# A change to a kernel

A Trainium2 kernel in raw Bass. Each change is traced through the code before it is run; then its result is given, and at the end why.

## The inputs

From the reference program:

~~~python
D_MODEL = 1024
BATCH = 1
SEQ = 256
DEPTH = 1
POOL_WIDTH = D_MODEL // 2
POOL_WINDOWS = (2, 4, 8, 16)
N_POOL_GROUPS = len(POOL_WINDOWS)
POOL_GROUP = POOL_WIDTH // N_POOL_GROUPS
N_HEADS = 8
HEAD_DIM = 64
ATTN_WIDTH = N_HEADS * HEAD_DIM
MOBA_BLOCK = 256
MOBA_TOPK = 3
Q_CHUNK = 32
D_FF = 4 * D_MODEL
N_BRANCHES = 2
IN_WIDTH = POOL_WIDTH + 3 * ATTN_WIDTH + N_BRANCHES * D_MODEL
EPS = 1e-6
NEG = -1e30
DEPTH_2 = 2
MIX_WIDTH = D_MODEL
CONV_WIDTH = MIX_WIDTH // 2
ATT_WIDTH = MIX_WIDTH - CONV_WIDTH
N_ATT_HEADS = ATT_WIDTH // HEAD_DIM
N_CONV_GROUPS = CONV_WIDTH // HEAD_DIM
CONV_K = 3
N_MEM = 256
N_XHEADS = 4
XHEAD_DIM = D_MODEL // N_XHEADS
D_FF_2 = 2816
Q_BLOCK = 128
IN_COLS = 3 * CONV_WIDTH + 3 * ATT_WIDTH + N_ATT_HEADS
SPLITS = [CONV_WIDTH, 2 * CONV_WIDTH, 3 * CONV_WIDTH,
          3 * CONV_WIDTH + ATT_WIDTH, 3 * CONV_WIDTH + 2 * ATT_WIDTH,
          3 * CONV_WIDTH + 3 * ATT_WIDTH]
_drawn_inputs = setup_inputs
def setup_inputs(seed=0):
    out = dict(first_inputs(seed))
    for name, value in second_inputs(seed + 1).items():
        if name != "x":
            out[name + "_2"] = value
    return out
def setup_inputs(seed=0):
    import zlib
    import numpy as np
    out = dict(_drawn_inputs(seed))
    spreads = {}
    factors = {'b_gate': 8.0,
     'pool_scale': 2.986,
     'norm_mix_post': 2.843,
     'norm_mlp_pre': 3.272,
     'norm_mlp_post': 3.352,
     'g_xattn_2': 7.108,
     'g_mem_2': 4.807}
    for name, (base, spread) in spreads.items():
        noise = np.random.default_rng([zlib.crc32(name.encode()), seed]).standard_normal(out[name].shape)
        drawn = base * np.exp(spread * noise) if base else spread * noise
        out[name] = __import__('jax').numpy.asarray(drawn.astype(out[name].dtype))
    for name, factor in factors.items():
        out[name] = (out[name] * factor).astype(out[name].dtype)
    return out
~~~

## The kernel

This version passes the check below. Parts that the changes do not touch are left out, as marked.

~~~python
from contextlib import ExitStack
import numpy as np
import concourse.bass as bass
from concourse import mybir
F32 = mybir.dt.float32
F32R = mybir.dt.float32r
ALU = mybir.AluOpType
ACT = mybir.ActivationFunctionType
AX = mybir.AxisListType
P = 128
D = 1024
S = 256
TOK = S // P
KT = D // P
BT = KT // 2
HEADS, DH = 8, 64
# ... lines 17 to 24 left out
F_STEP, F_LOW = 64, 32
WARM_X, WARM_FIRST, WARM_NORM = 3, 3, 7
UNIT = 2048
RING = 3
TRI = 3 * P
# ... lines 30 to 37 left out
TOTAL = B1_UNITS + LAYERS * LAYER
AHEAD = TOTAL + 2
assert LAYER % RING == 0 and MID % RING == 0 and FFN % RING == 0
# ... lines 41 to 59 stand in the diff
    def __init__(self, sem, names):
        self.sem, self.names, self.at = sem, names, 0
        assert len(set(names)) == len(names), names
    def upto(self, name, layer=0):
        return layer * len(self.names) + self.names.index(name) + 1
    def one(self, name):
        assert self.names[self.at] == name, (self.names[self.at], name)
        self.at += 1
        return 1
    def closed(self):
        assert self.at == len(self.names), self.names[self.at:]
def program(nc, x, mem, stream, cols, consts, sel, poolmat, poolw, gate_bias, post_gain, final_gain, out):
    with ExitStack() as ctx:
# ... lines 73 to 83 left out
        sT_hi, sT_lo = sb("sT_hi", [P, 8, S], F32R), sb("sT_lo", [P, 8, S], F32R)
        cst = sb("cst", [P, P + TRI + TRI + S])
        ident = cst[:, 0:P]
        negdist = cst[:, P:P + TRI]
        mask = cst[:, P + TRI:P + 2 * TRI]
        upto = cst[:, P + 2 * TRI:P + 2 * TRI + S]
        sel_r = sb("sel_r", [P, HEADS, P], F32R)
        ones = sb("ones", [P, 2])
        consts2 = sb("consts2", [P, 4, 2])
        colsA = sb("colsA", [P, C_B1 + LAYERS * L_COLS])
        colsL = sb("colsL", [P, L_COLS])
        gfin = sb("gfin", [P, D])
        scratch = sb("scratch", [P, D])
        stat = sb("stat", [P, 6, 6])
        soft = sb("soft", [P, 2, 16])
        inv_row = sb("inv_row", [P, S])
        inv_sq, inv_mem = sb("inv_sq", [P, S]), sb("inv_mem", [P, S])
        part = sb("part", [P, 4])
        xmax = sb("xmax", [P, 2, 8])
        rinv = sb("rinv", [P, 16])
        bcol = sb("bcol", [P, 1])
        bpick = sb("bpick", [P, HEADS])
        nlf = sb("nlf", [P, TOK, P])
        cT = sb("cT", [P, S], F32R)
        qk_tok = sb("qk_tok", [P, 2, TOK, 512])
        v_tok = sb("v_tok", [P, TOK, 512])
        qkT = sb("qkT", [P, 2, 4, S])
        Pb = sb("Pb", [P, 4, 512])
        PTb = sb("PTb", [P, 4, 512])
# ... lines 113 to 116 left out
        kTx = sb("kTx", [P, KT, S])
        Vx = sb("Vx", [P, TOK, D])
# ... lines 119 to 131 stand in the diff
        gates[0] = kTx[:, 0:4, :].rearrange("p k n -> p (k n)").rearrange("p (t n) -> p t n", t=TOK)
        gates[1] = kTx[:, 4:8, :].rearrange("p k n -> p (k n)").rearrange("p (t n) -> p t n", t=TOK)
# ... lines 134 to 137 left out
        yT = PTb[:, 2:4, :].rearrange("p a n -> p (a n)").rearrange("p (c n) -> p c n", c=4)
# ... lines 139 to 149 left out
        ps = ctx.enter_context(nc.psum_tensor("ps", [P, 8, 512], F32))
# ... lines 151 to 177 left out
        b_pe, b_act, b_dve = Steps(sem("b_pe"), B1_PE), Steps(sem("b_act"), B1_ACT), Steps(sem("b_dve"), B1_DVE)
        l_pe, l_act, l_dve = Steps(sem("l_pe"), L_PE), Steps(sem("l_act"), L_ACT), Steps(sem("l_dve"), L_DVE)
        ST_X, ST_MEM, ST_WOUT, ST_NORM1, ST_MLP, ST_LAYER = range(6)
# ... lines 181 to 187 stand in the diff
            return l * NST + (ST_LAYER + i)
        def rs(tile, t):
            return stat[:, tile, 4 + t:5 + t]
        def res_of(l, i):
            return l * PER_LAYER_RES + (8 + 4 * i + 4)
        def turns_before(l, i):
            return l * PER_LAYER_TURN + (3 + i) * BT
        def quarter_of(l, i, q):
            return l * PER_LAYER_QUARTERS + (12 + 3 * i + q + 1)
        def sums_of(l, i):
            return l * PER_LAYER_SUMS + (14 + 2 * i + 2)
# ... lines 199 to 204 left out
        def two_banks(b):
            return ps[:, b:b + 2, :].rearrange("p b (k n) -> p (b k) n", k=2)
# ... lines 207 to 218 left out
        def _(sp):
            def load(r3, c):
                if not (isinstance(r3, int) and 3 * r3 + c < RING):
                    sp.wait_ge(unit_lo, upto_unit(r3, c - RING))
                if isinstance(r3, int):
                    src = stream[(3 * r3 + c) % TOTAL]
                else:
                    src = stream[bass.ds(r3 * RING + c, 1)].rearrange("a p n -> p (a n)")
# ... lines 227 to 256 left out
        def _(pe):
            def mm(bank_ap, lh, rh, start, stop):
                return nc.tensor.matmul(bank_ap, lh, rh, start=start, stop=stop)
# ... lines 260 to 336 left out
                def one(k, f):
                    kk = 4 * part + k
                    if kk == 0:
                        hi_passes(k, f)
                        return mm(out(f), wh[:, k, tile(f)], xT_lo[:, kk, :], False, False)
                    mm(out(f), wh[:, k, tile(f)], xT_lo[:, kk, :], False, False)
                    return hi_passes(k, f)
# ... lines 344 to 366 left out
            def merged(r3, c, part, b, tiles=None, half_sem=None, between=None):
# ... lines 368 to 396 left out
                else:
                    if tiles is not None:
                        pe.wait_ge(turn_lo, tiles + BT)
# ... lines 400 to 412 left out
            def turn(src, banks, wait=None):
                for k in range(KT):
                    if wait is not None:
                        wait(k)
                    for t in range(TOK):
                        last = nc.tensor.transpose(ps[:, banks[k // 2], (k % 2) * S + t * P:(k % 2) * S + (t + 1) * P],
# ... lines 419 to 430 stand in the diff
                        rows = slice(e * DH, e * DH + DH)
                        last = mm(ps[:, 4 + e, o0:o0 + nk], qT[rows, hp, t * P:(t + 1) * P], kT[rows, hp, 0:nk],
# ... lines 433 to 438 left out
            def prob_turn(hp):
                for e in range(2):
                    for b in range(3):
                        last = nc.tensor.transpose(ps[:, 4 + e, b * P:(b + 1) * P],
# ... lines 443 to 455 stand in the diff
            pe.wait_ge(set_ready, 2)
            warm(WARM_X)
            pe.wait_ge(ident_in, 16)
            turn(res, N, wait=lambda k: pe.wait_ge(x_in[k // 4], 16))
# ... lines 460 to 464 left out
            pe.wait_ge(b_act.sem, b_act.upto("p"))
            pe.wait_ge(pool_in, 48)
            for g in range(4):
                o = ps[:, 6 + g // 2, (g % 2) * S:(g % 2) * S + S]
                pm = pmat if g < 2 else pmat2
                o0 = (g % 2) * TRI
                mm(o, p_tok[:, 0, g * P:(g + 1) * P], pm[:, o0:o0 + S], True, False)
                last = mm(o[:, P:S], p_tok[:, 1, g * P:(g + 1) * P], pm[:, o0 + S:o0 + TRI], False, True)
            last.then_inc(b_pe.sem, b_pe.one("pool_mean"))
            flipped(0, 3, 1, B)
            flipped(0, 4, 0, A)
            pe.wait_ge(b_dve.sem, BB("yT"))
            for g in range(4):
                last = mm(ps[:, 4 + g // 2, (g % 2) * S:(g % 2) * S + S], pw[:, g, :], yT[:, g, :], True, True)
            last.then_inc(b_pe.sem, b_pe.one("pool_mix"))
            flipped(0, 5, 1, A)
            pe.wait_ge(b_dve.sem, BB("qT"))
            wide(0, 6, 0, B)
            wide(0, 7, 1, B)
            for i in range(8):
                hp = i // 2
                if i == 2:
                    pe.wait_ge(b_act.sem, b_act.upto("v"))
                if i == 0:
                    pe.wait_ge(b_dve.sem, BB("kT"))
                if i in (4, 6):
                    pe.wait_ge(b_dve.sem, BB(f"gate{hp - 2}"))
                wide(0, 8 + i, i % 2, (A, B)[hp % 2])
                if i % 2 == 0:
                    if hp:
                        pe.wait_ge(b_dve.sem, BB(f"PT{hp - 1}"))
# ... lines 496 to 512 stand in the diff
            for i in range(4):
                tall(0, 20 + i, 2 * i, 4, i == 0, i == 3, xT_hi, xT_lo, tiles=BT)
            warm(WARM_NORM)
            turn(res, U, wait=lambda k: pe.wait_ge(res_ready, 2 if k < 4 else 4))
# ... lines 517 to 531 left out
            c0 = B1_UNITS - B1_MLP
# ... lines 533 to 546 left out
            with pe.Fori(0, LAYERS) as l:
# ... lines 548 to 579 left out
                def wait_act(n):
                    pe.wait_ge(l_act.sem, l_act.upto(n, l))
                def wait_dve(n):
                    pe.wait_ge(l_dve.sem, l_dve.upto(n, l))
# ... lines 584 to 586 left out
                turn(res, N, wait=lambda k: pe.wait_ge(res_ready, res_of(l, 0) - (2 if k < 4 else 0)))
# ... lines 588 to 599 left out
                wait_dve("qT")
                wide(L3, m0 + 5, 0, A)
                wide(L3, m0 + 6, 1, A)
                wait_dve("kT")
                flipped(L3, m0 + 7, 0, B)
                flipped(L3, m0 + 8, 1, B)
                wait_dve("cT")
# ... lines 607 to 613 stand in the diff
                values(0).then_inc(l_pe.sem, l_pe.one("PV0"))
# ... lines 615 to 621 stand in the diff
                values(1).then_inc(l_pe.sem, l_pe.one("PV1"))
# ... lines 623 to 660 stand in the diff
                wait_act("V1")
                tall(L3, m0 + 23, 4, 0, True, False, sT_hi, sT_lo)
                tall(L3, m0 + 24, 6, 0, False, True, sT_hi, sT_lo)
                turn(res, N, wait=lambda k: pe.wait_ge(res_ready, res_of(l, 1) - (2 if k < 4 else 0)))
# ... lines 665 to 669 left out
                flipped(L3, m0 + 28, 1, B, half_sem=l_pe.sem)
                def x_scores(h):
                    if h == 0:
                        wait_act("xqT0")
# ... lines 674 to 716 left out
        def _(act):
            copy, square, exp = ACT.Copy, ACT.Square, ACT.Exp
# ... lines 719 to 723 left out
            def turn_round(before, banks, gain):
                for b in range(BT):
                    act.wait_ge(turn_T, before + b + 1)
                    if gain is None:
                        last = nc.scalar.activation(xT_hi[:, 2 * b:2 * b + 2, :], tiles_of(banks[b]), copy)
                    else:
                        for k in (2 * b, 2 * b + 1):
                            last = nc.scalar.activation(xT_hi[:, k, :], tiles_of(banks[b])[:, k % 2, :], copy,
                                                        scale=gain[:, k:k + 1])
                    last.then_inc(turn_hi, 1)
            def squares(src, tile, before):
                for t in range(TOK):
                    if t or not isinstance(before, int) or before:
                        act.wait_ge(sums, before + t)
                    ap = src(t)
                    out_ = scratch[:, 0:ap.free_size()]
                    if len(ap.shape) == 3:
                        out_ = out_.rearrange("p (a n) -> p a n", a=ap.shape[1])
                    nc.scalar.activation(out_, ap, square, accum_out=stat[:, tile, t:t + 1]).then_inc(sums, 1)
# ... lines 743 to 751 left out
            def probs(hp):
                for e in range(2):
                    h = 2 * hp + e
                    for t, (o0, nk) in enumerate(((0, P), (P, S))):
                        pr = Pb[:, 2 * (hp % 2) + e, o0:o0 + nk]
# ... lines 757 to 762 stand in the diff
                act.wait_ge(unit_used, upto_unit(r3, c))
            def projected(banks, dst, tile):
                for t in range(TOK):
                    last = nc.scalar.activation(dst(t), ps[:, banks[t], :], copy, scale=rs(tile, t))
# ... lines 767 to 769 left out
            def wait_pe1(n):
                act.wait_ge(b_pe.sem, b_pe.upto(n))
            def wait_dve1(n):
                act.wait_ge(b_dve.sem, b_dve.upto(n))
            def did1(ins, n):
                ins.then_inc(b_act.sem, b_act.one(n))
            act.wait_ge(set_ready, 1)
            nc.scalar.activation(scratch[:, 0:2], ones[:], copy).then_inc(table_ready, 1)
# ... lines 778 to 797 left out
            nc.scalar.activation(sel_r[:], sel_in, copy).then_inc(sel_ready, 1)
            wait_pe1("pool_mix")
            for g in range(4):
                last = nc.scalar.activation(sT_hi[:, g, :], ps[:, 4 + g // 2, (g % 2) * S:(g % 2) * S + S], copy,
                                            scale=colsA[:, C_PSCALE + g:C_PSCALE + g + 1])
# ... lines 803 to 806 left out
            used(0, 7)
            did1(projected(B, lambda t: v_tok[:, t, :], T_FFN), "v")
# ... lines 809 to 822 stand in the diff
            round_unit(0, 21)
            turn_round(BT, (0, 1, 2, 3), None)
# ... lines 825 to 830 left out
            c0 = B1_UNITS - B1_MLP
            round_unit(0, c0 + 2)
            squares(res_t, T_FFN, 8)
            def sq_round(jr, j, tile):
                act.wait_ge(sq_ready, jr + j + 1)
                nc.scalar.activation(sT_hi[:, tile:tile + 4, :], sq, copy).then_inc(sq_hi, 1)
# ... lines 837 to 873 left out
            with act.Fori(0, LAYERS) as l:
                L3 = l * (LAYER // 3)
                def wait_pe(n):
                    act.wait_ge(l_pe.sem, l_pe.upto(n, l))
                def wait_dve(n):
                    act.wait_ge(l_dve.sem, l_dve.upto(n, l))
                def did(ins, n):
                    ins.then_inc(l_act.sem, l_act.one(n))
                def ffn(which, base):
                    fb = l * (2 * FB)
                    f0 = which * FB
                    if which == 0:
                        act.wait_ge(cols_ready, l + 1)
# ... lines 887 to 893 stand in the diff
                    def hid_round(jr, j, k0=0):
                        act.wait_ge(hid_ready, fb + jr + (f0 + j + 1))
                        nc.scalar.activation(sT_hi[:, k0:k0 + 2, :], hid, copy).then_inc(hid_hi, 1)
                    def gate_crossing(jr, j, b=0):
# ... lines 898 to 900 left out
                        nc.scalar.activation(gate_cross, cross_of(b), copy).then_inc(gate_crossed, 1)
                    def up_crossing(r3, c, jr, j, b=0):
# ... lines 903 to 905 left out
                        nc.scalar.activation(up_cross, cross_of(b + 2), copy).then_inc(up_crossed, 1)
# ... lines 907 to 948 left out
                nc.scalar.activation(forget_cols(w_hi, m0 + 4)[:, :, 0:HEADS], forget_raw(m0 + 4), copy).then_inc(unit_hi, 1)
# ... lines 950 to 952 left out
                wait_dve("fabs")
                did(nc.scalar.activation(f_exp[0:HEADS], f_abs[0:HEADS], exp, scale=-1.0), "fexp")
                act.wait_ge(l_act.sem, l_act.upto("fexp", l))
# ... lines 956 to 960 left out
                wait_dve("cum")
                did(nc.scalar.activation(cT[0:HEADS, :], f_cum[0:HEADS], copy), "cT_hi")
                unit(10)
# ... lines 964 to 984 stand in the diff
                wait_dve("y")
                for c in range(4):
                    last = nc.scalar.activation(sT_hi[:, c, :], accT[:, c, :], copy, scale=colsL[:, L_CONV + c:L_CONV + c + 1])
# ... lines 988 to 999 stand in the diff
                used(L3, m0 + 20)
                did(projected(B, lambda t: Vx[:, t, 512:1024], T_MEM), "V1")
                for i in range(23, 27):
# ... lines 1003 to 1009 stand in the diff
                unit(29)
                unit(30)
                act.wait_ge(rstd, rstd_done(in_layer(l, ST_XAT)))
                for h in range(XH):
                    wait_dve(f"xneg{h}")
                    for t in range(TOK):
                        last = nc.scalar.activation(Pb[:, h, t * S:(t + 1) * S], ps[:, h, t * S:(t + 1) * S], exp,
                                                    scale=rs(T_XAT, t), bias=xmax[:, 1, 2 * h + t:2 * h + t + 1],
# ... lines 1018 to 1035 left out
        def _(dve):
            sub, mul, add, mx = ALU.subtract, ALU.mult, ALU.add, ALU.max
# ... lines 1038 to 1042 left out
            def rest(dst, src, hi, gain=None):
                if gain is None:
                    return nc.vector.tensor_tensor(dst, src, hi.bitcast(F32), sub)
                return stt(out=dst, in0=src, scalar=gain, in1=hi.bitcast(F32), op0=mul, op1=sub)
            def turn_rest(before, banks, gain):
                for b in range(BT):
                    dve.wait_ge(turn_hi, before + b + 1)
                    if gain is None:
                        last = rest(xT_lo[:, 2 * b:2 * b + 2, :], tiles_of(banks[b]), xT_hi[:, 2 * b:2 * b + 2, :])
                    else:
                        for k in (2 * b, 2 * b + 1):
                            last = rest(xT_lo[:, k, :], tiles_of(banks[b])[:, k % 2, :], xT_hi[:, k, :], gain[:, k:k + 1])
                    last.then_inc(turn_lo, 1)
# ... lines 1056 to 1061 left out
            def maxima(hp, bias):
                for e in range(2):
                    h = 2 * hp + e
                    for t, (o0, nk) in enumerate(((0, P), (P, S))):
                        last = nc.vector.tensor_tensor_reduce(
                            out=Pb[:, 2 * (hp % 2) + e, o0:o0 + nk], in0=ps[:, 4 + e, o0:o0 + nk],
                            in1=bias(e)[:, o0:o0 + nk], scale=-1.0, scalar=BIG, op0=add, op1=ALU.min,
                            accum_out=soft[:, 0, 8 * t + h:8 * t + h + 1])
                return last
            def pair(ap, hp):
# ... lines 1072 to 1086 stand in the diff
            def wait_act1(n):
                dve.wait_ge(b_act.sem, b_act.upto(n))
            def wait_own1(n):
                dve.wait_ge(b_dve.sem, b_dve.upto(n))
            def did1(ins, n):
                ins.then_inc(b_dve.sem, b_dve.one(n))
# ... lines 1093 to 1114 left out
            did1(nc.vector.tensor_copy(yT, two_banks(6)), "yT")
# ... lines 1116 to 1118 left out
            wait_act1("ypT_hi")
# ... lines 1120 to 1124 left out
            did1(nc.vector.tensor_tensor(kT, two_banks(0), over(inv_row, 4), mul), "kT")
            rest_unit(0, 8)
            rest_unit(0, 9)
            rest_unit(0, 10)
# ... lines 1129 to 1138 stand in the diff
                    dve.wait_ge(sums, 4)
                for t in range(TOK):
                    last = stt(out=gates[hp][:, t, :], in0=ps[:, (A, B)[hp % 2][t], :], scalar=rs(T_FFN, t),
                               in1=gbias[:, hp * 512:(hp + 1) * 512], op0=mul, op1=add)
# ... lines 1143 to 1156 stand in the diff
            for half in range(2):
                for t in range(TOK):
# ... lines 1159 to 1193 left out
            c0 = B1_UNITS - B1_MLP
# ... lines 1195 to 1246 left out
            with dve.Fori(0, LAYERS) as l:
                L3 = l * (LAYER // 3)
                def wait_pe(n):
                    dve.wait_ge(l_pe.sem, l_pe.upto(n, l))
                def wait_act(n):
                    dve.wait_ge(l_act.sem, l_act.upto(n, l))
                def wait_own(n):
                    dve.wait_ge(l_dve.sem, l_dve.upto(n, l))
                def did(ins, n):
                    ins.then_inc(l_dve.sem, l_dve.one(n))
# ... lines 1257 to 1325 left out
                did(nc.vector.tensor_tensor(inv_sq[:], inv_row[:], inv_row[:], mul), "inv_sq")
# ... lines 1327 to 1332 left out
                did(nc.vector.tensor_tensor_reduce(out=bpick[:], in0=ident[:, 0:HEADS], in1=colsL[:, L_BF:L_BF + HEADS],
                                                   scale=1.0, scalar=0.0, op0=mul, op1=add, accum_out=bcol[:]), "bcol")
                unit(5)
                used(L3, m0 + 3)
                did(nc.vector.tensor_tensor(kT, two_banks(2), over(inv_row, 4), mul), "kT")
                unit(6)
                used(L3, m0 + 4)
                lo, hi = slice(F_LOW, F_LOW + HEADS), slice(0, HEADS)
                did(nc.vector.tensor_tensor(f_lo[hi], ps[lo, 4, 0:S], inv_row[lo, :], mul), "f_lo")
                did(nc.vector.tensor_tensor(f_hi[hi], ps[hi, 4, 0:S], inv_row[hi, :], mul), "f_hi")
# ... lines 1343 to 1347 left out
                wait_act("fln")
                did(stt(out=f_neg[hi], in0=f_all[hi], scalar=0.0, in1=f_ln[hi], op0=ALU.min, op1=sub, reverse1=True), "logf")
                wait_own("logf")
# ... lines 1351 to 1354 left out
                wait_act("cT_hi")
                did(nc.vector.tensor_tensor(cT[lo, :], f_cum[hi], cT[hi, :].bitcast(F32), sub), "cT")
# ... lines 1357 to 1359 left out
                wait_pe("S0")
                did(nc.vector.memset(uT[:, :, 0:2], 0.0), "pad")
                did(masked(0), "soft0")
# ... lines 1363 to 1368 stand in the diff
                wait_act("zc")
                wait_own("inv_sq")
                did(nc.vector.tensor_tensor(zcT, zcT, over(inv_sq, 4), mul), "zcs")
# ... lines 1372 to 1392 stand in the diff
                        w = colsL[:, L_WCONV + 4 * tap + c:L_WCONV + 4 * tap + c + 1]
                        src = uT[:, c, tap:tap + S]
                        if tap == 0:
                            last = nc.vector.tensor_scalar(accT[:, c, :], src, w, None, mul)
                        else:
                            last = stt(out=accT[:, c, :], in0=src, scalar=w, in1=accT[:, c, :], op0=mul, op1=add)
# ... lines 1399 to 1404 stand in the diff
                wait_own("u")
# ... lines 1406 to 1414 stand in the diff
                did(nc.vector.tensor_tensor(zbT, zbT, over(inv_row, 4), mul), "zbs")
                wait_own("cv0")
# ... lines 1417 to 1422 stand in the diff
                did(conv(2), "cv2")
                wait_own("cv2")
                did(nc.vector.tensor_tensor(accT[:, :, :], accT[:, :, :], zbT, mul), "y")
                unit(18)
                wait_act("yc_hi")
                wait_own("y")
# ... lines 1429 to 1454 stand in the diff
                used(L3, m0 + 22)
                for half in range(2):
# ... lines 1457 to 1460 left out
                wait_own("resconv")
# ... lines 1462 to 1467 left out
                did(nc.vector.tensor_scalar(xqT[:, 4:6, :], tiles_of(2), XDH ** -0.5, None, mul), "xqT1")
                used(L3, m0 + 28)
                did(nc.vector.tensor_scalar(xqT[:, 6:8, :], tiles_of(3), XDH ** -0.5, None, mul), "xqT2")
# ... lines 1471 to 1478 left out
                def x_norm(h):
# ... lines 1480 to 1482 left out
                    for t in range(TOK):
                        pr = Pb[:, h, t * S:(t + 1) * S]
# ... lines 1485 to 1513 left out
        def _(pool):
# ... lines 1515 to 1532 left out
            for hp in range(PAIRS):
                if hp == 1:
                    pool.wait_ge(b_pe.sem, b_pe.upto("pool_mean"))
                if hp >= 2:
                    pool.wait_ge(b_dve.sem, b_dve.upto(f"soft{hp - 2}"))
# ... lines 1538 to 1541 left out
            for i, n_sums, tile in ((ST_WOUT, 8, T_MIX), (ST_NORM1, 10, T_FFN), (ST_MLP, 14, T_MIX)):
                pool.wait_ge(sums, n_sums)
                if i != ST_NORM1:
                    nc.gpsimd.tensor_tensor(stat[:, T_MIX, 0:2], part[:, 0:2], part[:, 2:4], ALU.add).then_inc(part_sum, 1)
                    pool.wait_ge(part_sum, 1 if i == ST_WOUT else 2)
                statistic(i, tile, D)
            pool.wait_ge(cols_in, 16)
            with pool.Fori(0, LAYERS) as l:
# ... lines 1550 to 1556 stand in the diff
                        pool.wait_ge(sums, sums_of(l, n_sum))
                    statistic(in_layer(l, i), tile, width)
            pool.wait_ge(sums, sums_of(LAYERS, 0))
# ... lines 1560 to 1601 left out
def _constants():
# ... lines 1603 to 1608 left out
    upto = ok.T[0:P, :].astype(np.float32)
# ... lines 1610 to 1651 left out
~~~

## The check

Each version is built for the chip and then run in the instruction-level simulator with its race detector on. The run must end, and the outputs must be finite and agree with the reference within bounds. A version can fail by a data race, a semaphore race, a deadlock, NaN or inf, wrong values, a read of memory that it has not written, or a refusal by the build. The simulator fills memory that was never written with NaN and refuses most reads of bytes that still belong to an earlier tile.

## Change 1, to the kernel above

~~~diff
--- before.py
+++ after.py
@@ -41,19 +41,22 @@
 C_MIXPRE, C_MLPPRE, C_PSCALE, C_B1 = 0, 8, 16, 20
 L_FFN1, L_MIX, L_MEM, L_XAT, L_FFN2, L_CONV, L_ATT, L_WCONV, L_BF, L_COLS = 0, 8, 16, 24, 32, 40, 44, 48, 60, 68
 B1_PE = ["pool_mean", "pool_mix", "S0", "PT0", "PV0", "S1", "PT1", "PV1", "S2", "PT2",
-         "PV2", "S3", "PT3", "PV3", "To"]
-B1_ACT = ["p", "ypT_hi", "v", "exp0", "exp1", "exp2", "exp3",
-          "sig0", "sig1", "sig2", "sig3", "oT_hi"]
-B1_DVE = ["yT", "qT", "ypT_lo", "kT", "soft0", "gate0", "rinv0", "PT0", "O0", "soft1", "gate1", "rinv1", "PT1",
-          "O1", "soft2", "gate2", "rinv2", "PT2", "O2", "soft3", "gate3", "rinv3", "PT3", "O3", "oT_lo",
+         "PV2", "S3", "PT3", "PV3"]
+B1_ACT = ["p", "ypT_hi", "v", "exp0", "oT_hi0", "exp1", "oT_hi1", "exp2", "oT_hi2", "exp3",
+          "sig0", "sig1", "sig2", "sig3", "oT_hi3"]
+B1_DVE = ["yT", "qT", "ypT_lo", "kT", "soft0", "gate0", "rinv0", "pn0", "PT0", "soft1", "oT_lo0", "gate1", "rinv1", "pn1", "PT1",
+          "soft2", "oT_lo1", "gate2", "rinv2", "pn2", "PT2", "soft3", "oT_lo2", "gate3", "rinv3", "pn3", "PT3", "oT_lo3",
           "m1", "m2q0", "m2q1", "mh0", "m2q2", "m2q3", "mh1", "postmix", "postmlp"]
-L_PE = ["S0", "PT0", "PV0", "S1", "PT1", "PV1", "S2", "PT2", "PV2", "S3", "PT3", "PV3", "To", "ssq",
+L_PE = ["S0", "PT0", "PV0", "S1", "PT1", "PV1", "S2", "PT2", "PV2", "S3", "PT3", "PV3", "ssq",
         "XQ2", "SX0", "SX1", "SX2", "PX0", "SX3", "PX1", "PX2", "PX3"]
-L_ACT = ["fexp", "fln", "v", "cT_hi", "zc", "exp0", "exp1", "zb", "exp2", "exp3", "yc_hi", "ysq",
-         "oT_hi", "V1", "xqT0", "xexp0", "xexp1", "xexp2", "xexp3", "PX2", "PX3"]
-L_DVE = ["inv_sq", "qT", "bcol", "kT", "f_lo", "f_hi", "f", "fabs", "logf", "cum", "cT", "pad", "soft0", "rinv0", "PT0", "zcs", "u", "O0", "soft1",
-         "rinv1", "PT1", "O1", "soft2", "rinv2", "PT2", "cv0", "KT0", "O2", "soft3", "zbs", "cv1", "rinv3", "PT3",
-         "cv2", "y", "ycT_lo", "O3", "KT1", "oT_lo", "ysum", "V0", "ssq", "resconv", "xqT1", "xqT2",
+L_ACT = ["fexp", "fln", "v", "cT_hi", "zc", "exp0", "oT_hi0", "osq0", "exp1", "zb", "oT_hi1", "osq1", "exp2",
+         "oT_hi2", "osq2", "exp3", "yc_hi", "ysq",
+         "oT_hi3", "osq3", "V1", "xqT0", "xexp0", "xexp1", "xexp2", "xexp3", "PX2", "PX3"]
+L_DVE = ["inv_sq", "qT", "bcol", "kT", "f_lo", "f_hi", "f", "fabs", "logf", "cum", "cT", "pad", "soft0", "rinv0", "pn0", "PT0",
+         "zcs", "u", "oT_lo0", "soft1",
+         "rinv1", "pn1", "PT1", "oT_lo1", "soft2", "rinv2", "pn2", "PT2", "cv0", "KT0", "oT_lo2", "soft3", "zbs", "cv1", "rinv3",
+         "pn3", "PT3",
+         "cv2", "y", "ycT_lo", "KT1", "oT_lo3", "ysum", "osum", "V0", "ssq", "resconv", "xqT1", "xqT2",
          "xm0", "xneg0", "xm1", "xneg1", "xr0", "xn0", "xm2", "xneg2", "xr1", "xn1", "PX0", "xm3", "xneg3", "xr2", "xn2", "PX1",
          "xr3", "xn3"]
 class Steps:
@@ -119,13 +122,13 @@
         q_tok, k_tok = qk_tok[:, 0], qk_tok[:, 1]
         qT, kT = qkT[:, 0], qkT[:, 1]
         zcT = cu[:, 0].rearrange("p t n -> p (t n)").rearrange("p (c n) -> p c n", c=4)
-        ysum = zcT[:, 0, :]
+        ysum, osum = zcT[:, 0, :], zcT[:, 1, :]
         zbT = zb_tok[:, :, :].rearrange("p t n -> p (t n)").rearrange("p (c n) -> p c n", c=4)
         xqT = qkT[:, :, :, :].rearrange("p a k n -> p (a k) n")
         mem_tok = kTx[:, :, :].rearrange("p k n -> p (k n)").rearrange("p (t n) -> p t n", t=TOK)
         f_lo, f_hi, f_all, f_abs, f_exp, f_ln, f_neg, f_cum = (
             PTb[:, i // 2, (i % 2) * S:(i % 2) * S + S] for i in range(8))
-        o_tok, ysq = q_tok, k_tok.rearrange("p t n -> p (t n)").rearrange("p (c n) -> p c n", c=4)
+        osq, ysq = (a.rearrange("p t n -> p (t n)").rearrange("p (c n) -> p c n", c=4) for a in (q_tok, k_tok))
         gate_sum, gate_act, up_sum, hid = (tiles2(Pb[:, i, :]) for i in range(4))
         gate_scaled, gate_cross, up_cross = (tiles2(PTb[:, i, :]) for i in range(3))
         gates = [None] * 4
@@ -181,7 +184,7 @@
         ST_FFN1, ST_MIX, ST_ATT, ST_CONV, ST_XAT, ST_FFN2, NST = range(7)
         T_FFN, T_MEM, T_MIX, T_CONV, T_ATT, T_XAT = range(6)
         SQ_TILE = (0, 0, 4)
-        PER_LAYER_RES, PER_LAYER_TURN, PER_LAYER_QUARTERS, PER_LAYER_SUMS = 16, 6 * BT, 15, 10
+        PER_LAYER_RES, PER_LAYER_TURN, PER_LAYER_QUARTERS, PER_LAYER_SUMS = 16, 6 * BT, 15, 8
         def rstd_done(i):
             return 3 * i + 3
         def in_layer(l, i):
@@ -419,12 +422,6 @@
                                                    src[:, t, k * P:(k + 1) * P], ident)
                     if k % 2 == 1:
                         last.then_inc(turn_T, 1)
-            def turn_half(src, banks, k0):
-                for k in range(4):
-                    for t in range(TOK):
-                        last = nc.tensor.transpose(ps[:, banks[k // 2], (k % 2) * S + t * P:(k % 2) * S + (t + 1) * P],
-                                                   src[:, t, (k0 + k) * P:(k0 + k + 1) * P], ident)
-                return last
             def scores(hp, forget):
                 for t, (o0, nk) in enumerate(((0, P), (P, S))):
                     for e in range(2):
@@ -443,13 +440,11 @@
                                                    Pb[:, 2 * (hp % 2) + e, b * P:(b + 1) * P], ident)
                 return last
             def values(hp):
-                for e in range(2):
-                    h = 2 * hp + e
-                    pt = PTb[:, 2 * (hp % 2) + e, :]
-                    c0 = TRI + e * DH
-                    mm(ps[:, 4, c0:c0 + DH], pt[:, 0:P], v_tok[:, 0, h * DH:(h + 1) * DH], True, True)
-                    mm(ps[:, 5, c0:c0 + DH], pt[:, P:2 * P], v_tok[:, 0, h * DH:(h + 1) * DH], True, False)
-                    last = mm(ps[:, 5, c0:c0 + DH], pt[:, 2 * P:3 * P], v_tok[:, 1, h * DH:(h + 1) * DH], False, True)
+                for t, (q0, p0, p1) in enumerate(((0, 0, S), (P, S, TRI))):
+                    for e in range(2):
+                        h = 2 * hp + e
+                        last = mm(ps[e * DH:(e + 1) * DH, 7, q0:S], v_tok[:, t, h * DH:(h + 1) * DH],
+                                  PTb[:, 2 * (hp % 2) + e, p0:p1], t == 0, t == 1)
                 return last
             A, B, N, U = (0, 1), (2, 3), (4, 5, 6, 7), (0, 1, 2, 3)
             BB = lambda n: b_dve.upto(n)
@@ -496,17 +491,15 @@
                         values(hp - 1).then_inc(b_pe.sem, b_pe.one(f"PV{hp - 1}"))
                     scores(hp, False).then_inc(b_pe.sem, b_pe.one(f"S{hp}"))
                 else:
-                    pe.wait_ge(b_act.sem, b_act.upto(f"exp{hp}"))
+                    pe.wait_ge(b_dve.sem, BB(f"pn{hp}"))
                     prob_turn(hp).then_inc(b_pe.sem, b_pe.one(f"PT{hp}"))
             pe.wait_ge(b_dve.sem, BB("gate3"))
             def values3():
                 pe.wait_ge(b_dve.sem, BB("PT3"))
                 values(3).then_inc(b_pe.sem, b_pe.one("PV3"))
             tall(0, 16, 0, 0, True, False, sT_hi, sT_lo, between=values3)
-            pe.wait_ge(b_dve.sem, BB("O3"))
-            turn_half(o_tok, (6, 7), 0).then_inc(b_pe.sem, b_pe.one("To"))
             tall(0, 17, 2, 0, False, True, sT_hi, sT_lo)
-            pe.wait_ge(b_dve.sem, BB("oT_lo"))
+            pe.wait_ge(b_dve.sem, BB("oT_lo3"))
             tall(0, 18, 4, 4, True, False, sT_hi, sT_lo)
             tall(0, 19, 6, 4, False, True, sT_hi, sT_lo)
             turn(m_tok, (0, 1, 2, 3), wait=lambda k: pe.wait_ge(b_dve.sem, BB("mh0" if k < 4 else "mh1")))
@@ -607,7 +600,7 @@
                 scores(0, True).then_inc(l_pe.sem, l_pe.one("S0"))
                 wait_act("v")
                 flipped(L3, m0 + 9, 0, A)
-                wait_act("exp0")
+                wait_dve("pn0")
                 prob_turn(0).then_inc(l_pe.sem, l_pe.one("PT0"))
                 flipped(L3, m0 + 10, 1, A)
                 wait_dve("PT0")
@@ -615,7 +608,7 @@
                 scores(1, True).then_inc(l_pe.sem, l_pe.one("S1"))
                 wait_act("zc")
                 flipped(L3, m0 + 11, 0, B)
-                wait_act("exp1")
+                wait_dve("pn1")
                 prob_turn(1).then_inc(l_pe.sem, l_pe.one("PT1"))
                 flipped(L3, m0 + 12, 1, B)
                 wait_dve("PT1")
@@ -623,38 +616,40 @@
                 scores(2, True).then_inc(l_pe.sem, l_pe.one("S2"))
                 pe.wait_ge(mem_in, l * 16 + 32)
                 def mem_wait(k):
-                    if k == 4:
+                    if k == 2:
                         wait_act("zb")
-                turn(mem_tok, (6, 7, 2, 3), wait=mem_wait)
+                    elif k == 6:
+                        wait_dve("oT_lo1")
+                turn(mem_tok, (6, 2, 3, 7), wait=mem_wait)
                 tl = turns_before(l, 2)
                 wait_dve("u")
                 flipped(L3, m0 + 13, 0, A, tiles=tl)
-                wait_act("exp2")
+                wait_dve("pn2")
                 prob_turn(2).then_inc(l_pe.sem, l_pe.one("PT2"))
                 flipped(L3, m0 + 14, 1, A, tiles=tl)
                 wait_dve("PT2")
                 values(2).then_inc(l_pe.sem, l_pe.one("PV2"))
                 scores(3, True).then_inc(l_pe.sem, l_pe.one("S3"))
                 flipped(L3, m0 + 15, 0, B)
-                wait_act("exp3")
+                wait_dve("pn3")
                 prob_turn(3).then_inc(l_pe.sem, l_pe.one("PT3"))
                 flipped(L3, m0 + 16, 1, B)
                 wait_dve("PT3")
                 values(3).then_inc(l_pe.sem, l_pe.one("PV3"))
                 wait_dve("KT0")
                 wide(L3, m0 + 17, 0, A)
-                wait_dve("O3")
-                turn_half(o_tok, (4, 5), 0).then_inc(l_pe.sem, l_pe.one("To"))
                 wide(L3, m0 + 18, 1, A)
                 wait_dve("KT1")
                 wide(L3, m0 + 19, 0, B)
                 wide(L3, m0 + 20, 1, B)
                 wait_dve("V0")
-                for t in range(TOK):
-                    last = mm(ps[:, 0, 2 * t:2 * t + 2], ysum[:, t * P:(t + 1) * P], ones[:, 0:2], True, True)
+                for i, row in enumerate((ysum, osum)):
+                    for t in range(TOK):
+                        c = 4 * i + 2 * t
+                        last = mm(ps[:, 0, c:c + 2], row[:, t * P:(t + 1) * P], ones[:, 0:2], True, True)
                 last.then_inc(l_pe.sem, l_pe.one("ssq"))
                 wait_dve("ycT_lo")
-                wait_dve("oT_lo")
+                wait_dve("oT_lo3")
                 tall(L3, m0 + 21, 0, 4, True, False, sT_hi, sT_lo)
                 tall(L3, m0 + 22, 2, 4, False, True, sT_hi, sT_lo)
                 wait_dve("ssq")
@@ -757,6 +752,9 @@
                         last = nc.scalar.activation(pr, pr, exp, scale=-1.0, bias=soft[:, 0, 8 * t + h:8 * t + h + 1],
                                                     accum_out=soft[:, 1, 8 * t + h:8 * t + h + 1])
                 return last
+            def turned_values(hp, gain):
+                return nc.scalar.activation(sT_hi[:, 4 + hp, :], ps[:, 7, 0:S], copy,
+                                            scale=1.0 if gain is None else gain[:, hp:hp + 1])
             A, B, N, U = (0, 1), (2, 3), (4, 5, 6, 7), (0, 1, 2, 3)
             res_t = lambda t: res[:, t, :]
             def used(r3, c):
@@ -809,14 +807,17 @@
             round_unit(0, 10)
             for hp in range(PAIRS):
                 round_unit(0, 11 + 2 * hp)
+                if hp:
+                    wait_pe1(f"PV{hp - 1}")
+                    did1(turned_values(hp - 1, None), f"oT_hi{hp - 1}")
                 wait_dve1(f"soft{hp}")
                 did1(probs(hp), f"exp{hp}")
                 round_unit(0, 12 + 2 * hp)
             for i in range(4):
                 wait_dve1(f"gate{i}")
                 did1(nc.scalar.activation(gates[i], gates[i], ACT.Sigmoid), f"sig{i}")
-            wait_pe1("To")
-            did1(nc.scalar.activation(sT_hi[:, 4:8, :], ps[:, 6:8, :].rearrange("p b (k n) -> p (b k) n", k=2), copy), "oT_hi")
+            wait_pe1("PV3")
+            did1(turned_values(3, None), "oT_hi3")
             act.dma_start(gpost, post_gain).then_inc(gpost_in, 16)
             round_unit(0, 19)
             round_unit(0, 20)
@@ -887,7 +888,7 @@
                     g = colsL[:, (L_FFN1, L_FFN2)[which]:][:, 0:KT]
                     turn_round(turns_before(l, 0 if which == 0 else 5), U, g)
                     round_unit(L3, base + 2)
-                    squares(res_t, T_FFN, sums_of(l, (0, 4)[which]) - 2)
+                    squares(res_t, T_FFN, sums_of(l, (0, 3)[which]) - 2)
                     def gate(jr, j):
                         act.wait_ge(gate_by_rms, fb + jr + (f0 + j + 1))
                         nc.scalar.activation(gate_act, gate_scaled, ACT.Silu).then_inc(gate_silu, 1)
@@ -964,21 +965,28 @@
                 used(L3, m0 + 8)
                 did(nc.scalar.activation(zcT, two_banks(2), copy), "zc")
                 unit(11)
+                def values_in(hp):
+                    wait_pe(f"PV{hp}")
+                    did(turned_values(hp, colsL[:, L_ATT:L_ATT + 4]), f"oT_hi{hp}")
+                    did(nc.scalar.activation(osq[:, hp, :], ps[:, 7, 0:S], square), f"osq{hp}")
                 wait_dve("soft0")
                 did(probs(0), "exp0")
                 unit(12)
                 unit(13)
+                values_in(0)
                 wait_dve("soft1")
                 did(probs(1), "exp1")
                 unit(14)
                 used(L3, m0 + 12)
                 did(nc.scalar.activation(zbT, two_banks(2), copy), "zb")
-                turn_round(turns_before(l, 2), (6, 7, 2, 3), colsL[:, L_MEM:L_MEM + KT])
+                values_in(1)
+                turn_round(turns_before(l, 2), (6, 2, 3, 7), colsL[:, L_MEM:L_MEM + KT])
                 wait_dve("soft2")
                 did(probs(2), "exp2")
                 unit(15)
                 unit(16)
                 unit(17)
+                values_in(2)
                 wait_dve("soft3")
                 did(probs(3), "exp3")
                 unit(18)
@@ -988,12 +996,7 @@
                 did(last, "yc_hi")
                 did(nc.scalar.activation(ysq, accT[:, :, :], square), "ysq")
                 unit(19)
-                wait_pe("To")
-                for c in range(4):
-                    last = nc.scalar.activation(sT_hi[:, 4 + c, :], ps[:, 4 + c // 2, (c % 2) * S:(c % 2) * S + S], copy,
-                                                scale=colsL[:, L_ATT + c:L_ATT + c + 1])
-                did(last, "oT_hi")
-                squares(lambda t: o_tok[:, t, :], T_ATT, sums_of(l, 2) - 2)
+                values_in(3)
                 unit(20)
                 unit(21)
                 unit(22)
@@ -1003,7 +1006,7 @@
                     unit(i)
                 turn_round(turns_before(l, 3), N, colsL[:, L_XAT:L_XAT + KT])
                 unit(27)
-                squares(res_t, T_XAT, sums_of(l, 3) - 2)
+                squares(res_t, T_XAT, sums_of(l, 2) - 2)
                 unit(28)
                 used(L3, m0 + 26)
                 did(nc.scalar.activation(xqT[:, 0:4, :], two_banks(0), copy, scale=XDH ** -0.5), "xqT0")
@@ -1072,15 +1075,18 @@
                 return ap.rearrange("p (t h) -> p t h", t=2)[:, :, 2 * hp:2 * hp + 2]
             def inverse_sums(hp):
                 return nc.vector.reciprocal(pair(rinv[:], hp), pair(soft[:, 1, :], hp))
+            def divided(hp):
+                for e in range(2):
+                    for t, (o0, nk) in enumerate(((0, P), (P, S))):
+                        pr = Pb[:, 2 * (hp % 2) + e, o0:o0 + nk]
+                        h = 8 * t + 2 * hp + e
+                        last = nc.vector.tensor_scalar(pr, pr, rinv[:, h:h + 1], None, mul)
+                return last
             def probs_T(hp):
                 a = 2 * (hp % 2)
                 return nc.vector.tensor_copy(PTb[:, a:a + 2, 0:TRI], ps[:, 4:6, 0:TRI])
-            def values_out(hp):
-                for t in range(TOK):
-                    o = o_tok[:, t, hp * P:(hp + 1) * P].rearrange("p (e d) -> p e d", e=2)
-                    r = rinv[:, 8 * t + 2 * hp:8 * t + 2 * hp + 2].unsqueeze(2).to_broadcast([P, 2, DH])
-                    last = nc.vector.tensor_tensor(o, ps[:, 4 + t, TRI:512].rearrange("p (e d) -> p e d", e=2), r, mul)
-                return last
+            def values_rest(hp, gain):
+                return rest(sT_lo[:, 4 + hp, :], ps[:, 7, 0:S], sT_hi[:, 4 + hp, :], None if gain is None else gain[:, hp:hp + 1])
             A, B, N, U = (0, 1), (2, 3), (4, 5, 6, 7), (0, 1, 2, 3)
             def wait_pe1(n):
                 dve.wait_ge(b_pe.sem, b_pe.upto(n))
@@ -1129,10 +1135,11 @@
             dve.wait_ge(gbias_in, 16)
             for hp in range(PAIRS):
                 wait_pe1(f"S{hp}")
-                if hp:
-                    did1(values_out(hp - 1), f"O{hp - 1}")
                 dve.wait_ge(alibi_ready, hp + 1)
                 did1(maxima(hp, lambda e: alibi[hp % 2][:, e * TRI:(e + 1) * TRI]), f"soft{hp}")
+                if hp:
+                    wait_act1(f"oT_hi{hp - 1}")
+                    did1(values_rest(hp - 1, None), f"oT_lo{hp - 1}")
                 rest_unit(0, 11 + 2 * hp)
                 used(0, 9 + 2 * hp)
                 if hp == 0:
@@ -1143,14 +1150,13 @@
                 did1(last, f"gate{hp}")
                 wait_act1(f"exp{hp}")
                 did1(inverse_sums(hp), f"rinv{hp}")
+                wait_own1(f"rinv{hp}")
+                did1(divided(hp), f"pn{hp}")
                 wait_pe1(f"PT{hp}")
                 did1(probs_T(hp), f"PT{hp}")
-                wait_own1(f"rinv{hp}")
                 rest_unit(0, 12 + 2 * hp)
-            wait_pe1("PV3")
-            did1(values_out(3), "O3")
-            wait_act1("oT_hi")
-            did1(rest(sT_lo[:, 4:8, :], two_banks(6), sT_hi[:, 4:8, :]), "oT_lo")
+            wait_act1("oT_hi3")
+            did1(values_rest(3, None), "oT_lo3")
             rest_unit(0, 19)
             wait_act1("sig3")
             used(0, 17)
@@ -1363,6 +1369,8 @@
                 unit(11)
                 wait_act("exp0")
                 did(inverse_sums(0), "rinv0")
+                wait_own("rinv0")
+                did(divided(0), "pn0")
                 wait_pe("PT0")
                 did(probs_T(0), "PT0")
                 unit(12)
@@ -1372,21 +1380,23 @@
                 used(L3, m0 + 10)
                 wait_own("zcs")
                 did(nc.vector.tensor_tensor(uT[:, :, 2:2 + S], two_banks(0), zcT, mul), "u")
-                wait_own("rinv0")
+                wait_act("osq0")
                 wait_pe("S1")
-                did(values_out(0), "O0")
+                did(values_rest(0, colsL[:, L_ATT:L_ATT + 4]), "oT_lo0")
                 did(masked(1), "soft1")
                 unit(13)
                 wait_act("exp1")
                 did(inverse_sums(1), "rinv1")
+                wait_own("rinv1")
+                did(divided(1), "pn1")
                 wait_pe("PT1")
                 did(probs_T(1), "PT1")
                 unit(14)
-                wait_own("rinv1")
+                wait_act("osq1")
                 wait_pe("S2")
-                did(values_out(1), "O1")
+                did(values_rest(1, colsL[:, L_ATT:L_ATT + 4]), "oT_lo1")
                 did(masked(2), "soft2")
-                turn_rest(turns_before(l, 2), (6, 7, 2, 3), colsL[:, L_MEM:L_MEM + KT])
+                turn_rest(turns_before(l, 2), (6, 2, 3, 7), colsL[:, L_MEM:L_MEM + KT])
                 unit(15)
                 def conv(tap):
                     for c in range(4):
@@ -1399,6 +1409,8 @@
                     return last
                 wait_act("exp2")
                 did(inverse_sums(2), "rinv2")
+                wait_own("rinv2")
+                did(divided(2), "pn2")
                 wait_pe("PT2")
                 did(probs_T(2), "PT2")
                 unit(16)
@@ -1406,9 +1418,9 @@
                 did(conv(0), "cv0")
                 used(L3, m0 + 14)
                 did(nc.vector.tensor_tensor(kTx[:, 0:4, :], two_banks(0), over(inv_mem, 4), mul), "KT0")
-                wait_own("rinv2")
+                wait_act("osq2")
                 wait_pe("S3")
-                did(values_out(2), "O2")
+                did(values_rest(2, colsL[:, L_ATT:L_ATT + 4]), "oT_lo2")
                 did(masked(3), "soft3")
                 unit(17)
                 wait_act("zb")
@@ -1417,6 +1429,8 @@
                 did(conv(1), "cv1")
                 wait_act("exp3")
                 did(inverse_sums(3), "rinv3")
+                wait_own("rinv3")
+                did(divided(3), "pn3")
                 wait_pe("PT3")
                 did(probs_T(3), "PT3")
                 wait_own("cv1")
@@ -1429,26 +1443,22 @@
                 for c in range(4):
                     last = rest(sT_lo[:, c, :], accT[:, c, :], sT_hi[:, c, :], colsL[:, L_CONV + c:L_CONV + c + 1])
                 did(last, "ycT_lo")
-                wait_pe("PV3")
-                wait_own("rinv3")
-                did(values_out(3), "O3")
                 used(L3, m0 + 16)
                 did(nc.vector.tensor_tensor(kTx[:, 4:8, :], two_banks(2), over(inv_mem, 4), mul), "KT1")
                 unit(19)
-                wait_act("oT_hi")
-                for c in range(4):
-                    last = rest(sT_lo[:, 4 + c, :], two_banks(4)[:, c, :], sT_hi[:, 4 + c, :],
-                                colsL[:, L_ATT + c:L_ATT + c + 1])
-                did(last, "oT_lo")
+                wait_act("osq3")
+                did(values_rest(3, colsL[:, L_ATT:L_ATT + 4]), "oT_lo3")
                 wait_act("ysq")
                 did(nc.vector.tensor_reduce(ysum, ysq.rearrange("p c n -> p n c"), AX.X, add), "ysum")
+                did(nc.vector.tensor_reduce(osum, osq.rearrange("p c n -> p n c"), AX.X, add), "osum")
                 unit(20)
                 used(L3, m0 + 18)
                 did(projected(A, lambda t: Vx[:, t, 0:512], T_MEM), "V0")
                 unit(21)
                 unit(22)
                 wait_pe("ssq")
-                did(nc.vector.tensor_copy(stat[:, T_CONV, 0:2], ps[:, 0, 0:4:2]), "ssq")
+                nc.vector.tensor_copy(stat[:, T_CONV, 0:2], ps[:, 0, 0:4:2])
+                did(nc.vector.tensor_copy(stat[:, T_ATT, 0:2], ps[:, 0, 4:8:2]), "ssq")
                 unit(23)
                 unit(24)
                 dve.wait_ge(rstd, rstd_done(in_layer(l, ST_CONV)))
@@ -1550,7 +1560,7 @@
                 pool.wait_ge(turn_lo, turns_before(l, 0))
                 nc.gpsimd.tensor_copy(colsL[:], colsA[:, bass.ds(l * L_COLS + C_B1, L_COLS)]).then_inc(cols_ready, 1)
                 for i, (tile, n_sum, width) in enumerate((
-                        (T_FFN, 0, D), (T_MIX, 1, D), (T_ATT, 2, 512), (T_CONV, None, 512), (T_XAT, 3, D), (T_FFN, 4, D))):
+                        (T_FFN, 0, D), (T_MIX, 1, D), (T_ATT, None, 512), (T_CONV, None, 512), (T_XAT, 2, D), (T_FFN, 3, D))):
                     if n_sum is None:
                         pool.wait_ge(l_dve.sem, l_dve.upto("ssq", l))
                     else:
~~~

### Trace

1. The diff, in order.
- Step lists: `To` and every `O*` go. `oT_hi0..3`, `osq0..3`, `pn0..3`, `oT_lo0..3` and `osum` come in.
- `osum = zcT[:, 1, :]`; `o_tok` becomes `osq`, a [P,4,S] view of `q_tok`.
- `PER_LAYER_SUMS` goes 10 to 8, and the sums indices are renumbered.
- `turn_half` is removed. `values` writes transposed V output to `ps[e*64:.., 7, q0:S]`.
- PE waits on `pn{hp}` instead of `exp{hp}`. The memory turn uses banks (6,2,3,7) with waits at k=2 and k=6. `ssq` writes 8 columns of bank 0.
- ACT gains `turned_values` and `values_in`, and loses the `To` evacuation and the ATT squares.
- DVE gains `divided`, `values_rest`, `osum` and a second stat copy.
- Pool's T_ATT entry now waits on `ssq`.

2. Arithmetic of `values`. `prob_turn` leaves block 0 = keys 0 × queries 0, block 1 = keys 0 × queries 1, block 2 = keys 1 × queries 1. For t=0 the moving operand is `PTb[..., 0:256]`, output columns 0:256. For t=1 it is 256:384, output 128:256. K=128, M=64, so the output has 64 partitions from 0 or 64. Head h=2hp+e lands on rows e*64.., matching feature chunk hp of 128 rows. The layout is the one that `sT[:, 4+hp, :]` needs.

3. Do the two interleaved groups clear each other's bits? Order: (t0,e0 start), (t0,e1 start), (t1,e0), (t1,e1). The Trainium skill's PSUM page gives the zero region as bank × written quadrants. e=0 owns quadrants 0-1 and e=1 owns 2-3, so the second start leaves the first group's bits set. Columns 0:128 end without a stop flag of their own; that page says last_mm has no observable effect on hardware, and t=1, which carries the stop flag, only adds to 128:256.

4. Bank 7 reuse in block 1. PE does `wait PT{hp-1}`, then `values(hp-1)`. The DVE order is soft1, oT_lo0, gate1, rinv1, pn1, PT1. So PT1 on the counter implies oT_lo0, which waited `oT_hi0`; both readers are finished before values(1). The same holds for hp=2 and 3: `values3` waits PT3, behind oT_lo2. The first use, values(0), follows DVE's `yT` read of banks 6-7 by DVE order up to PT0. `tall(0,18,4,4..)` waits `oT_lo3`. ACT and DVE never read bank 7 together, because oT_lo waits oT_hi.

5. Bank 7 reuse in the layer. ACT reads it twice (`oT_hi`, `osq`); DVE waits `osq{hp}`, the later one. values(1) waits PT1, after oT_lo0. The memory turn reaches bank 7 at k=6, where `wait_dve("oT_lo1")` stands; banks 2 and 3 start at k=2, where `wait_act("zb")` stands. `turn_round` and `turn_rest` both use (6,2,3,7). values(2) waits PT2, which DVE issues after that `turn_rest`. values(3) waits PT3, after oT_lo2. Layer `tall` 21 waits oT_lo3.

6. Can the memory turn deadlock on `oT_lo1`? DVE needs unit 14, osq1 and S2. PE has issued PV1 and S2 already. ACT runs soft1 → exp1, unit 14, `used(m0+12)`, zb, then values_in(1), before `turn_round`. None of these needs the turn's last quarter. No cycle here.

7. Other new waits, hp=0: PE waits pn0 ← rinv0 ← exp0 ← soft0 ← S0; PT0, flipped 10, PV0, S1 follow. ACT passes units 12 and 13 (13 needs at most a buffer that unit 10 held, used before PV0) and reaches values_in(0). DVE oT_lo0 waits osq0 and S1, both reachable, then soft1 releases exp1. Middle trip, hp=2: ACT's unit 17 comes before values_in(2) and needs unit 14, which PE runs before PV2. Last, hp=3: ACT goes exp3, unit 18, y, yc_hi, ysq, unit 19, values_in(3); DVE issues y before unit 18, and KT1 needs only flipped 16. PE reaches PV3 after DVE's PT3.

8. Block 1 waits: pn0 now sits behind gate0 with `used(0, 9)`. PE runs `wide(0, 9)` before waiting pn0. For hp=3, `used(0,15)` against `wide(0,15)` before pn3 is the same. oT_lo{hp-1} needs ACT's round 11+2hp, which needs unit 8+2hp, issued before PV{hp-1}. No cycle.

9. `one()` asserts order. DVE layer issue: soft0, rinv0, pn0, PT0, zcs, u, oT_lo0, soft1, rinv1, pn1, PT1, oT_lo1, soft2, rinv2, pn2, PT2, cv0, KT0, oT_lo2, soft3, zbs, cv1, rinv3, pn3, PT3, cv2, y, ycT_lo, KT1, oT_lo3, ysum, osum, V0, ssq. That is the list. ACT: zc, exp0, oT_hi0, osq0, exp1, zb, oT_hi1, osq1, exp2, oT_hi2, osq2, exp3, yc_hi, ysq, oT_hi3, osq3, V1: equal. Block 1 ACT ends sig0..3, oT_hi3: equal.

10. `divided` reads `rinv` after `wait_own` and rewrites Pb after `exp`; column 8t+2hp+e is the sum ACT accumulated for that head and query tile. Is a Pb slot rewritten too early? Maxima(hp+2) on DVE follows its wait on PE's PT{hp}. Scaling rows by the reciprocal before the V product equals scaling afterwards.

11. `sT_hi[:, 4+hp]` is written earlier than before. Its earlier printed readers are PE talls; PV0 comes after them in PE order, and the TensorE page says matmuls complete in order. The DVE residue reads precede PT0, on which PV0 depends. Some aliases in lines 134-149 are left out; nothing printed puts a live buffer there.

12. osq over `q_tok`: last read by `osum`, which waits osq3; the next layer's ACT write follows PV0, hence DVE's PT0. osum over zcT tile 1: the last printed use, `u`, is known complete through later `wait_own("y")`. PE reads osum after V0, which DVE issues later. `ssq`: columns 0,2 give T_CONV and 4,6 T_ATT; each start clears bits only, so earlier columns keep data. The first stat copy has no increment, but the second follows it on strict-FIFO DVE and carries it.

13. Sums: layer base 14+8l. FFN1 → 16, MIX → 18, XAT starts at sums_of(l,2)-2 = 18 → 20, FFN2 starts at 20 → 22, the next base. Final wait sums_of(LAYERS,0) = 16+8·LAYERS. Consistent. Pool's statistic for T_ATT waits ssq; DVE waits for ST_CONV's rstd, the later of the two.

14. Removed waits: `To` also preceded `act.dma_start(gpost...)`. gpost's bytes are in lines left out. PV3 still follows all of block 1's score, transpose and value matmuls, and ACT has waited for gate3, so none of these printed readers before that point is exposed. Operands: each DVE residue has one PSUM input, ACT reads PSUM, Pool touches none.

15. Weighing: no fault appears. The riskiest new access is bank 7 shared by values and the memory turn; `wait_dve("oT_lo1")` at k==6 and PT2 after `turn_rest` close it. The remaining doubt is the aliases left out. The forecast is that the version passes.

Verdict before the run: it passes the check (chance of passing: 86 in 100).

### Result

The version passed the check. It also gave the right result on a Trainium2 chip.

## Why change 1 passed

A near version failed with a data race:

~~~text
PsumBankConflict: PSUM bank conflict (core 0): Activation READ(ps) and the earlier PE WRITE(ps) both use PSUM bank 4, partitions 0-31, and nothing orders them: the earlier instruction is PE instruction #415 and engine Activation is only synchronized with PE instructions through #412.
Prior Instruction I-583 :  PE Matmult out=[dt.float32@ps_set+2176:[[4096, 128], [1, 256]]] in=[dt.float32@qkT_set+1280:[[2048, 64], [1, 256]], dt.float32@qkT_set+384:[[2048, 64], [1, 128]]] start_tensor_calc=False stop_tensor_calc=True tile_size=(64, 128) tile_position=(0, 0) 
[cut]
~~~

From that version to this one (the hunks that bear on the fault; 8 others are left out):

~~~diff
--- before.py
+++ after.py
@@ -441,9 +441,9 @@
                 return last
             def values(hp):
-                for q, b, t in ((0, 0, 0), (1, 1, 0), (1, 2, 1)):
+                for t, (q0, p0, p1) in enumerate(((0, 0, S), (P, S, TRI))):
                     for e in range(2):
                         h = 2 * hp + e
-                        last = mm(ps[e * DH:(e + 1) * DH, 4 + q, TRI:512], v_tok[:, t, h * DH:(h + 1) * DH],
-                                  PTb[:, 2 * (hp % 2) + e, b * P:(b + 1) * P], b != 2, b != 1)
+                        last = mm(ps[e * DH:(e + 1) * DH, 7, q0:S], v_tok[:, t, h * DH:(h + 1) * DH],
+                                  PTb[:, 2 * (hp % 2) + e, p0:p1], t == 0, t == 1)
                 return last
             A, B, N, U = (0, 1), (2, 3), (4, 5, 6, 7), (0, 1, 2, 3)
@@ -617,7 +617,9 @@
                 pe.wait_ge(mem_in, l * 16 + 32)
                 def mem_wait(k):
-                    if k == 4:
+                    if k == 2:
                         wait_act("zb")
-                turn(mem_tok, (6, 7, 2, 3), wait=mem_wait)
+                    elif k == 6:
+                        wait_dve("oT_lo1")
+                turn(mem_tok, (6, 2, 3, 7), wait=mem_wait)
                 tl = turns_before(l, 2)
                 wait_dve("u")
@@ -752,5 +754,5 @@
                 return last
             def turned_values(hp, gain):
-                return nc.scalar.activation(sT_hi[:, 4 + hp, :].rearrange("p (t n) -> p t n", t=2), ps[:, 4:6, TRI:512], copy,
+                return nc.scalar.activation(sT_hi[:, 4 + hp, :], ps[:, 7, 0:S], copy,
                                             scale=1.0 if gain is None else gain[:, hp:hp + 1])
             A, B, N, U = (0, 1), (2, 3), (4, 5, 6, 7), (0, 1, 2, 3)
~~~

The place most easily broken is the gap between PE's `values(hp - 1)` and ACT's read of its result. PE issues `scores(hp, ...)` right behind it with no wait between, while ACT waits only for `PV{hp-1}`.

Here `values` writes `ps[e * DH:(e + 1) * DH, 7, q0:S]` and `turned_values` reads `ps[:, 7, 0:S]`. `scores` writes `ps[:, 4 + e, ...]`, so the overlapping accesses are in different banks. Bank 7 is rewritten only after both readers: `values` waits `PT{hp}`, which DVE issues after the previous `oT_lo`, and the memory turn waits `wait_dve("oT_lo1")` at `k == 6`.

The near version put the result in columns `TRI:512` of banks 4 and 5. Its message names a PE write at element 2176, which is 4 × 512 + 128, from `qkT` offsets 1280 and 384: `scores(1)`, query tile 1, e = 0. ACT was synchronized through #412, likely the last matmul of `PV0`; #415 is then the third scores matmul, likely in block 1. The Activation is not named; likely it is `turned_values(0)`.

Disjoint columns do not help. The PSUM page makes two engines in one bank and quadrant at once a collision, whatever the address, and the message applies that rule.

The trace in hindsight. Steps 4 and 5 decided it: they show each rewrite of a `values` result in bank 7 held behind its readers. They never state the other half, that `scores` overlaps ACT's read and writes only banks 4 and 5; the last step named the memory turn as riskiest instead. Steps 11 and 14 rested on left-out lines (aliases, `gpost`). The passing run found no fault in these in the simulator, and the chip run gave the right result.

To carry over. When a matmul result's place in PSUM or its evacuating engine changes, list what PE issues between the result's semaphore and the reader's completion, and compare banks and quadrants, not columns. Then check that the next writer of the new bank waits for the last reader.
